# A change to a kernel

A Trainium2 kernel in Tile for eight cores. Each change is traced through the code before it is run; then its result is given, and at the end why.

## The inputs

From the reference program:

~~~python
D_MODEL = 1024
BATCH = 1
SEQ = 512
DEPTH = 1
GRID_W = 64
CTX_LEN = 256
N_BRANCH = 4
MIX_WIDTH = D_MODEL // N_BRANCH
POOL_WINDOWS = (2, 4, 8, 16)
POOL_GROUPS = len(POOL_WINDOWS)
FNET_GROUPS = 4
HYENA_ORDER = 2
HYENA_BANDS = 16
HYENA_POS_DIM = 1 + 2 * HYENA_BANDS
HYENA_FILTER_HIDDEN = 64
HYENA_DECAY_TARGET = 1e-2
HYENA_FAST_DECAY = 0.3
HYENA_SLOW_DECAY = 1.5
HYENA_DECAY_SHIFT = 0.05
SHORT_CONV = 3
NA_HEAD_DIM = 64
NA_HEADS = MIX_WIDTH // NA_HEAD_DIM
NA_WIN_H = 8
NA_WIN_W = 16
FFN_HIDDEN = 2816
EPS = 1e-6
NEG_INF = -1e30
POOL_OFF = 0
FNET_OFF = POOL_OFF + MIX_WIDTH
HYENA_OFF = FNET_OFF + MIX_WIDTH
NA_OFF = HYENA_OFF + 3 * MIX_WIDTH
GATE_OFF = NA_OFF + 3 * MIX_WIDTH
IN_WIDTH = GATE_OFF + N_BRANCH * D_MODEL
kernel_name = 'hybrid_pool_fnet_hyena_natten_dit_block'
~~~

The reference program's inputs, by name, type and shape, before any split over the cores:

~~~text
x: bfloat16 [1, 512, 1024]
c: bfloat16 [1, 1024]
ctx: bfloat16 [1, 256, 1024]
c_ctx: bfloat16 [1024]
w_mod: bfloat16 [1, 1024, 6144]
b_mod: bfloat16 [1, 6144]
norm1_g: bfloat16 [1, 1024]
norm2_g: bfloat16 [1, 1024]
w_in: bfloat16 [1, 1024, 6144]
pool_w: bfloat16 [1, 4, 64, 64]
pool_scale: bfloat16 [1, 256]
hyena_conv_w: bfloat16 [1, 3, 768]
hyena_conv_b: bfloat16 [1, 768]
hyena_filt_w1: bfloat16 [1, 33, 64]
hyena_filt_b1: bfloat16 [1, 64]
hyena_filt_w2: bfloat16 [1, 64, 64]
hyena_filt_b2: bfloat16 [1, 64]
hyena_filt_w3: bfloat16 [1, 64, 1024]
hyena_filt_b3: bfloat16 [1, 1024]
hyena_freq: bfloat16 [1, 64]
hyena_skip: bfloat16 [1, 2, 256]
na_rpb: bfloat16 [1, 4, 15, 31]
w_branch: bfloat16 [1, 4, 256, 1024]
w_out: bfloat16 [1, 1024, 1024]
ffn_w_up: bfloat16 [1, 1024, 5632]
ffn_conv_w: bfloat16 [1, 3, 2816]
ffn_conv_b: bfloat16 [1, 2816]
ffn_w_down: bfloat16 [1, 2816, 1024]
final_norm_g: bfloat16 [1024]
~~~

## The kernel

This version passes the check below. Parts that the changes do not touch are left out, as marked.

~~~python
import math
import ml_dtypes
import numpy as np
import concourse.bass as bass
from concourse import mybir
from concourse.libnrt import CoreAddress, get_dma_mask_from_physical
from concourse.replica_groups import logical_to_physical_core_id
BF = mybir.dt.bfloat16
F32 = mybir.dt.float32
AF = mybir.ActivationFunctionType
OP = mybir.AluOpType
ALL = ("core_a", "core_b", "hbm")
QUAD = ("core_a", "core_b")
D, L, C, EPS = 1024, 512, 256, 1e-6
FH = 2816
def input_shard_spec():
    return {
        "pool_w": (None, QUAD, None, "hbm"),
        "pool_scale": (None, ALL),
        "hyena_skip": (None, None, ALL),
        "na_rpb": (None, QUAD, None, None),
        "w_branch": (None, None, None, ALL),
        "w_out": (None, None, ALL),
        "ffn_w_down": (None, ALL, None),
        "ffn_conv_w": (None, None, ALL),
        "ffn_conv_b": (None, ALL),
    }
def _bf(a):
    return np.ascontiguousarray(np.asarray(a, np.float64).astype(np.float32)).astype(ml_dtypes.bfloat16)
def _f32(a):
    return np.ascontiguousarray(np.asarray(a, np.float64).astype(np.float32))
def _rows(a):
    n = a.shape[0] // 128
    return a.reshape(n, 128, a.shape[1]).transpose(1, 0, 2).reshape(128, -1)
def _tables():
# ... lines 36 to 56 left out
    for gi, w in enumerate(wins):
        P = np.zeros((L, L))
        for o in range(L):
            lo, hi = max(0, o - w // 2), min(L, o - w // 2 + w)
            P[lo:hi, o] = 1.0 / (hi - lo)
            P[o, o] -= 1.0
        pt[gi, :, 0] = P[0:128, 0:128]
# ... lines 64 to 72 left out
    sign = np.tile((-1.0) ** np.arange(128)[None, :, None], (8, 1, 1))
# ... lines 74 to 81 left out
    tabs["mask"] = _f32(np.tile(np.where(ok, 0.0, -1e30)[::-1], (2, 1)))
    tabs["flip"] = _bf(np.kron(np.eye(2), np.eye(64)[::-1]))
    return tabs
def kernel(tc, ins, outs):
    nc = tc.nc
    ET = mybir.EngineType
    with (
        tc.sbuf_pool(name="sb", bufs=1) as sb,
        tc.psum_pool(name="pmm", bufs=6) as pmm,
        tc.psum_pool(name="psc", bufs=1) as psc,
        tc.tile_pool(name="dr", bufs=1, space=bass.MemoryType.DRAM) as dr,
        tc.manual_schedule(engines={ET.PE, ET.Activation, ET.DVE, ET.Pool, ET.SP}),
    ):
        _body(tc, ins, outs, sb, pmm, psc, dr)
def _body(tc, ins, outs, sb, pmm, psc, dr):
    nc = tc.nc
    V, S, G, T = nc.vector, nc.scalar, nc.gpsimd, nc.tensor
    X = mybir.AxisListType.X
# ... lines 100 to 105 left out
    def mm():
        return pmm.tile([128, 512], F32, name="mm")
    def tpt():
        return mm()[:].bitcast(BF)
    def tile(shape, dt, name, tag=None):
        return sb.tile(shape, dt, name=name, tag=tag or name)
    dma = nc.sync.dma_start
    recent = []
    def big(dst, src, after=None):
        i = nc.sync.dma_start(dst, src)
        for d in [after] * (after is not None) + recent[-5:-4]:
            tc.add_manual_dep(
                i.ins, d.ins.name,
                mybir.DependencyInfo(mybir.DependencyClass.Sync, mybir.DependencyReason.DATA),
                reason="bulk loads in flight",
            )
        recent.append(i)
        return i
# ... lines 124 to 139 left out
    PIECES = ((0, 4), (4, 8)), ((0, 4), (4, 6), (6, 8))
    rse = [[tile([128, 8, 32 * (b - a)], BF, f"rse{hf}{a}") for a, b in PIECES[hf]] for hf in range(2)]
    xt = tile([128, 2, 4, 64], BF, "xt")
    xe = [tile([128, 8, 256], BF, f"xe{i}") for i in range(2)]
    ctt = tile([128, 2, 4, 32], BF, "ctt")
    cte = tile([128, 8, 256], BF, "cte")
    wb_in = ins["w_branch"][0]
    bufs = [*xe, mAe, cte, mBe, yPe, yFe, yHe, yNe, *mge, *x1e, *sqe, *x1r, *rse[0], *rse[1]]
    with tc.collective(replica_groups=[list(range(8))], shared_outs=[a[:] for a in bufs], sems=len(bufs) + 2) as cc:
        sems = list(cc.sems)
# ... lines 150 to 207 left out
        V.memset(fe[:], EPS)
        def bcast(dst, src, pat, acq):
            sem = sems.pop(0)
            n = cc.remote_dma_broadcast_einops(dst, src, remote_sem=sem, **pat)
            cc.wait_inc(sem, n, acquire=[acq])
        AG = dict(repeat="R p f -> S p R f")
        YP = dict(repeat="R p s f -> S (R p) s f")
        def warm(n, w=512):
            ps = mm()
            for _ in range(n):
                T.matmul(ps[:, 0:w], ones[:], wsrc[:, 0:w], start=True, stop=True)
# ... lines 219 to 247 left out
        after = V.tensor_copy(xt[:, 1], tv[1][:, :, 0:64])
        bcast(xe[0][:], xt[:, 0].rearrange("p k t -> p (k t)"), AG, xe[0][:])
        psA = mm()
        for j in range(2):
            for k in range(8):
                T.matmul(psA[:, 2 * j:2 * j + 2], wA[:, k, 128 * j:128 * j + 128], cact[:, k, :], start=k == 0, stop=k == 7)
        V.tensor_copy(mA[:], psA[:, 0:4])
        bcast(mAe[:], mA[:], AG, mAe[:])
        bcast(xe[1][:], xt[:, 1].rearrange("p k t -> p (k t)"), AG, xe[1][:])
        S.activation(tiny[:, 1:2], tiny[:, 0:1], AF.Sin)
        for s in range(2):
# ... lines 259 to 277 left out
        def load_gate(b):
            for q in range(2):
                big(Wg[:, 4 * q:4 * q + 4, b, :], win[:, 4 * q:4 * q + 4, bass.ds(pid * 128 + 2048 + 1024 * b, 128)])
        load_gate(0)
        I2P = 1.0 / (2 * math.pi)
        MAGIC = 1.5 * 2.0 ** 23
# ... lines 284 to 286 left out
        def sin_reduce(ps):
            S.activation(yn[:], ps, AF.Identity, bias=magic[:, 0:1])
            V.scalar_tensor_tensor(yn[:], yn[:], MAGIC, ps, OP.subtract, OP.subtract)
# ... lines 290 to 306 left out
        V.tensor_copy(ctt[:, 1], tv[1][:, :, 64:96])
        bcast(cte[:], ctt[:].rearrange("p h k t -> p (h k t)"), AG, cte[:])
        G.memset(h1[64:65, :], 1.0)
        G.memset(h2[64:65, :], 1.0)
# ... lines 311 to 315 left out
        rows = dr.tile([15, 127], BF, name="rows", addr_space="Local")
# ... lines 317 to 327 left out
        for h in range(2):
            dma(bias[64 * h:64 * h + 64], bass.AP(rv.tensor, rv.offset, [[1, 64], [127, 15], [1, 64]]))
        for h, lo in ((0, 0), (1, 64)):
            G.tensor_tensor(
                B2[64 * h:64 * h + 64, lo:lo + 960].rearrange("p (d c) -> p d c", d=15),
                bias[64 * h:64 * h + 64],
                mask[64 * h:64 * h + 64].unsqueeze(1).to_broadcast([64, 15, 64]),
# ... lines 335 to 358 left out
        def load_up(q, s, after=None):
            big(Wup[:, 4 * q:4 * q + 4, 352 * s:352 * s + 352], wup[:, 4 * q:4 * q + 4, bass.ds(pid * 352 + FH * s, 352)], after)
        load_up(0, 1)
        load_up(1, 1)
        MT = ((0, 128), (128, 128), (256, 96))
        hT = tile([128, 8, 512], BF, "hT", "t6")
        hcT = tile([128, 8, 256], BF, "hcT", "t5")
        def shift_scale(dst, src, k, w, eng):
            dv = dst[:, k, :].rearrange("p (r t) -> p r t", r=8)
            if eng is S:
                S.activation(dv, src, AF.Identity, bias=bX[:, k, w:w + 1], scale=aX[:, k, w:w + 1])
            else:
                V.tensor_scalar(dv, src, aX[:, k, w:w + 1], bX[:, k, w:w + 1], OP.mult, OP.add)
        for k in range(8):
            shift_scale(hT, xe[k // 4][:, :, 64 * (k % 4):64 * (k % 4) + 64], k, 0, S if k in (1, 5) else V)
        V.scalar_tensor_tensor(w1f[:], w1b[:], I2P, fqb[0:34], OP.mult, OP.mult)
        for j in range(3):
            V.tensor_scalar(dg[0:96, j, :], ident[0:96, 0:96], pc[0:96, 72 + j:73 + j], None, OP.mult)
        def proj(ps, lo, n):
            for k in range(8):
                T.matmul(ps, W1[:, k, lo:lo + n], hT[:, k, :], start=k == 0, stop=k == 7)
        gt = tile([128, 4, 512], BF, "gt", "t2")
        def gate(b, hf):
            ps = mm()
            hs = slice(256 * hf, 256 * hf + 256)
            for j in range(2):
                for k in range(8):
                    T.matmul(ps[:, 256 * j:256 * j + 256], Wg[:, k, b + j, :], hT[:, k, hs], start=k == 0, stop=k == 7)
                    if j and k == 7:
                        S.activation(gt[:, b:b + 2, hs], ps[:].rearrange("p (j t) -> p j t", j=2), AF.Tanh, scale=0.5)
                    yield
        def step(g, n):
            for _ in range(n):
                next(g)
        psH = mm()
        proj(psH[0:96, :], 0, 96)
        psc0 = psc.tile([128, 2, 512], F32, name="sc")
# ... lines 396 to 399 left out
        V.scalar_tensor_tensor(w2f[:], w2b[:], I2P, fqb[:], OP.mult, OP.mult)
        S.activation(h1[0:64, :], yn[:], AF.Sin, scale=-2 * math.pi)
        psQ = mm()
        proj(psQ[:], 224, 128)
        qT = tile([64, 256], BF, "qT")
        kT = tile([64, 512], BF, "kT")
        psC = mm()
        for i in range(4):
            for j in range(3):
# ... lines 409 to 418 left out
        sin_reduce(psc0[0:64, 1, :])
        S.activation(h2[0:64, :], yn[:], AF.Sin, scale=-2 * math.pi)
        psF0 = mm()
        proj(psF0[:], 96, 128)
        uPF = tile([128, 512], BF, "uPF")
        S.copy(uPF[:], psF0[:])
        psV = mm()
        for i in range(4):
            for k in range(8):
                T.matmul(psV[:, 64 * i:64 * i + 64], hT[:, k, 128 * i:128 * i + 128], W1[:, k, 352:416], start=k == 0, stop=k == 7)
        vn = tile([128, 6, 64], BF, "vn")
        S.copy(vn[:, 0:4, :], psV[:, 0:256].rearrange("p (i c) -> p i c", i=4))
        def ctx_cols(ks, eng):
            for k in ks:
                shift_scale(hcT, cte[:, :, 32 * k:32 * k + 32], k, 1, eng)
        ctx_cols(range(5), V)
        ps3 = mm()
        for i in range(4):
            T.matmul(ps3[:, 128 * i:128 * i + 128], h2[:, 128 * i:128 * i + 128], w3b[:].rearrange("k s c -> k (s c)"), start=True, stop=True)
# ... lines 438 to 440 left out
        hpm = tile([128, 4, 2, 2, 64], BF, "hpm")
        for n, op in enumerate((OP.add, OP.subtract)):
            V.tensor_tensor(hpm[:, :, n, 0].rearrange("p i (o c) -> p i o c", o=2), hr5[:, :, :, 0, :], hr5[:, :, :, 1, :], op)
        hf0 = hr5[0:1, 0, :, 0, :].unsqueeze(1).to_broadcast([1, 2, 2, 32])
        V.tensor_copy(hpm[0:1, 0, :, 0].rearrange("p s (o c) -> p s o c", o=2), hf0)
        V.tensor_scalar(hpm[:, :, :, 1], hpm[:, :, :, 0], sgn, None, OP.mult)
        psM = mm()
        for i in range(4):
            T.matmul(psM[:, 96 * i:96 * i + 96], uPF[:, 128 * i:128 * i + 128], Mx[:], start=True, stop=True)
# ... lines 450 to 453 left out
        ctx_cols(range(5, 8), S)
        S.activation(vm[:, :, 3::2], vm[:, :, 2::2], AF.Copy, scale=sgn)
        def conv_fwd(z):
            psZ = mm()
            for s, tab in enumerate((hA, hB)):
                for ft in range(2):
                    lo = s * 128 + ft * 64
                    for i in range(4):
                        T.matmul(psZ[:, lo:lo + 64], tab[:, i, 128 * ft:128 * ft + 128], z[:, i, :], start=i == 0, stop=i == 3)
            return psZ
        def conv_mul(psZ, o):
            p1 = tile([128, 2, 128], F32, f"p1{o}", "p1")
            p2 = tile([128, 2, 128], F32, f"p2{o}", "p2")
            zv = psZ[:, 0:256].rearrange("p (s f c) -> p s f c", s=2, f=4)
            for a, p in ((0, p1), (1, p2)):
                V.tensor_tensor(p[:].rearrange("p s (f c) -> p s f c", f=4), zv, Kt[:, a, :, 32 * o:32 * o + 32].unsqueeze(1).to_broadcast([128, 2, 4, 32]), OP.mult)
            Y = tile([128, 2, 128], BF, f"Y{o}")
            V.tensor_tensor(Y[:, 0], p1[:, 0], p2[:, 1], OP.add)
            V.tensor_tensor(Y[:, 1], p1[:, 1], p2[:, 0], OP.subtract)
            return Y
        def conv_inv(Y, gate, dst):
            psI = mm()
            for i in range(4):
                for s, tab in enumerate((hA, hB)):
                    for ft in range(2):
                        T.matmul(psI[:, 64 * i:64 * i + 64], tab[:, ft, 128 * i:128 * i + 128], Y[:, s, 64 * ft:64 * ft + 64], start=s == 0 and ft == 0, stop=s == 1 and ft == 1)
            V.tensor_tensor(zt[:], psI[:, 0:256].rearrange("p (i h c) -> p i h c", i=4, h=2), gate, OP.mult)
            V.tensor_tensor(dst, zt[:, :, 0], zt[:, :, 1], OP.add)
        zt = tile([128, 4, 2, 32], F32, "zt")
        psZ = conv_fwd(uz[:].rearrange("p i h c -> p i (h c)"))
        psP = mm()
        for j in range(4):
            blocks = [(j, 0 if j == 0 else (2 if j == 3 else 1))]
            if j > 0:
                blocks.append((j - 1, 3))
            if j < 3:
                blocks.append((j + 1, 4))
            for n, (i, b) in enumerate(blocks):
                T.matmul(psP[0:32, 128 * j:128 * j + 128], vm[:, i, 0], ptab[:, b, :], start=n == 0, stop=n == len(blocks) - 1)
        psn = mm()
        ha5 = ha[:].rearrange("p (i o d c) -> p i d o c", i=4, o=2, d=2)
        for i in range(4):
            for d in range(2):
                T.matmul(psn[:, 0:64], ones[:], ha5[:, i, d], start=i == 0 and d == 0, stop=i == 3 and d == 1)
        nm = tile([128, 2, 32], F32, "nm")
        rn = tile([128, 2, 32], F32, "rn")
        V.tensor_scalar(nm[:], psn[:, 0:64].rearrange("p (o c) -> p o c", o=2), EPS, None, OP.add)
        tap = tile([1, 2, 64], BF, "tap")
        V.tensor_tensor(tap[:].rearrange("p h (o c) -> p h o c", o=2), skb[:].unsqueeze(1).to_broadcast([1, 2, 2, 32]), nm[0:1].unsqueeze(1).to_broadcast([1, 2, 2, 32]), OP.mult)
        psK = mm()
        for s in (1, 0):
            for ft in range(2):
                lo = 256 * s + 128 * ft
                for i in range(4):
                    T.matmul(psK[:, lo:lo + 128], kCS[:, s, i, 128 * ft:128 * ft + 128], hpm[:, i, s].rearrange("p h c -> p (h c)"), start=i == 0, stop=s == 1 and i == 3)
                if s == 0:
                    T.matmul(psK[:, lo:lo + 128], ones[0:1, :], tap[:].rearrange("p h c -> p (h c)"), start=False, stop=True)
        V.reciprocal(rn[:], nm[:])
        xg = tile([128, 4, 2, 2, 32], F32, "xg")
# ... lines 513 to 516 left out
        Y = conv_mul(psZ, 0)
        psX = mm()
        for k in range(8):
            T.matmul(psX[0:64, 0:256], W1[:, k, 288:352], hcT[:, k, :], start=k == 0, stop=k == 7)
# ... lines 521 to 527 left out
        S.copy(psf[:], psv[:])
        S.activation(yP[:], psP[0:32, :], AF.Identity, scale=psf[:, 0:1])
        bcast(yPe[:], yP[:].rearrange_multi_partition("(p s) f -> p s f", s=2), YP, yPe[:])
        S.activation(tiny[:, 1:2], tiny[:, 0:1], AF.Exp)
        z1 = tile([128, 4, 2, 32], BF, "z1")
        z2 = tile([128, 4, 32], BF, "z2")
        PT = tile([128, 6, 256], BF, "PT")
        def scores(t):
            sc = psc.tile([128, 2, 512], F32, name="sc")
            T.matmul(sc[:, 0, :], qT[:, 128 * t:128 * t + 128], kT[:], start=True, stop=False)
            T.matmul(sc[:, 0, :], flip[:], B2[:, bass.ds(hinv * 256 + (3 - 2 * t) * 64, 512)], start=False, stop=True)
            T.matmul(sc[:, 1, 0:256], qT[:, 128 * t:128 * t + 128], kcT[:], start=True, stop=True)
            scf = sc[:].rearrange("p b n -> p (b n)")[:, 0:768]
            nmx = tile([128, 1], F32, f"nmx{t}")
            V.tensor_reduce(nmx[:], scf, X, OP.max, negate=True)
            Pb = tile([128, 768], BF, f"Pb{t}")
            sm = tile([128, 1], F32, f"sm{t}")
            S.activation(Pb[:], scf, AF.Exp, bias=nmx[:, 0:1], accum_out=sm[:])
            return Pb, sm
        def soft(t, Pb, sm):
            V.reciprocal(sm[:], sm[:])
            V.tensor_scalar(Pb[:], Pb[:], sm[:, 0:1], None, OP.mult)
        def turn(t, Pb, eng):
            tp = tpt()
            for i in range(6):
                T.transpose(tp[:, 128 * i:128 * i + 128], Pb[:, 128 * i:128 * i + 128], ident[:])
            (S.copy if eng is S else V.tensor_copy)(PT[:, :, 128 * t:128 * t + 128], tp[:, 0:768].rearrange("p (i q) -> p i q", i=6))
        Pb0, sm0 = scores(0)
        g = gate(0, 0)
# ... lines 557 to 562 left out
        Y = conv_mul(psZ, 1)
        Pb1, sm1 = scores(1)
        psF = mm()
        for j in range(2):
            for n, (tab, lo) in enumerate(((fC, 2), (fS, 4))):
                for i in range(4):
                    T.matmul(psF[:, 64 * j:64 * j + 64], tab[:, i, 128 * j:128 * j + 128], vm[:, i, lo:lo + 2].rearrange("p h c -> p (h c)"), start=n == 0 and i == 0, stop=n == 1 and i == 3)
        yf = tile([128, 4, 32], BF, "yf")
        S.copy(yf[:].rearrange("p (h j) c -> p h j c", h=2), psF[:, 0:128].rearrange("p (j h c) -> p h j c", j=2, h=2))
# ... lines 572 to 579 left out
        S.copy(yF[:], tpf[0:32, 0:512])
        bcast(yFe[:], yF[:].rearrange_multi_partition("(p s) f -> p s f", s=2), YP, yFe[:])
        step(g, 6)
        turn(1, Pb1, V)
# ... lines 584 to 586 left out
        S.copy(yH[:], tph[0:32, 0:512])
        bcast(yHe[:], yH[:].rearrange_multi_partition("(p s) f -> p s f", s=2), YP, yHe[:])
        step(g, 2)
        psO = mm()
        for i in range(6):
            T.matmul(psO[0:64, 0:256], vn[:, i, :], PT[:, i, :], start=i == 0, stop=i == 5)
        after = V.tensor_copy(yN[:], psO[0:64, 0:256])
        bcast(yNe[:], yN[:].rearrange_multi_partition("(p s) f -> p s f", s=4), YP, yNe[:])
        wout = tile([128, 8, 128], BF, "wout")
        for q in range(2):
            big(wout[:, 4 * q:4 * q + 4, :], ins["w_out"][0].rearrange("(k p) n -> p k n", p=128)[:, 4 * q:4 * q + 4, :], after)
        mbt = [tile([128, 4, 256], BF, f"mbt{hf}", ("t9", "t11")[hf]) for hf in range(2)]
        msum = [tile([128, 256], BF, f"msum{hf}") for hf in range(2)]
        def branch(hf, bs):
            hs = slice(256 * hf, 256 * hf + 256)
            pss = mm()
            for b in bs:
                ps = pss[:, 256 * (b - bs[0]):256 * (b - bs[0]) + 256]
                if b < 3:
                    ye = (yPe, yFe, yHe)[b]
                    for s in range(2):
                        T.matmul(ps, wbr[:, b, s, :], ye[:, s, hs], start=s == 0, stop=s == 1)
                else:
                    for s in range(4):
                        T.matmul(ps, wna[:, hf, s, :], yNe[:, s, :], start=s == 0, stop=s == 3)
            n = len(bs)
            m = mbt[hf]
            V.scalar_tensor_tensor(m[:, bs[0]:bs[0] + n, :], gt[:, bs[0]:bs[0] + n, hs], 1.0, pss[:, 0:256 * n].rearrange("p (b t) -> p b t", b=n), OP.add, OP.mult)
            if n == 2:
                V.tensor_tensor(msum[hf][:], m[:, 0, :], m[:, 1, :], OP.add)
            elif bs[0] == 2:
                V.tensor_tensor(msum[hf][:], msum[hf][:], m[:, 2, :], OP.add)
            else:
                V.tensor_tensor(mg[hf][:], msum[hf][:], m[:, 3, :], OP.add)
        branch(0, (0, 1))
        tpx = tpt()
        for i in range(4):
            T.transpose(tpx[:, 128 * i:128 * i + 128], xoc[:, i, :], ident[:])
        for m, (lo, n) in enumerate(MT):
            T.transpose(tpx[0:n, 512 + 4 * m:516 + 4 * m], prc[:, lo:lo + n], ident[0:4, 0:4])
        xoT = tile([128, 512], F32, "xoT")
        S.copy(xoT[:], tpx[:, 0:512])
        cw = tile([128, 3, 4], F32, "cw")
        V.memset(cw[:], 0.0)
        for m, (lo, n) in enumerate(MT):
            V.tensor_copy(cw[0:n, m, :], tpx[0:n, 512 + 4 * m:516 + 4 * m])
        psB = mm()
        for j in range(4):
            for k in range(8):
                T.matmul(psB[:, j:j + 1], wB[:, k, 128 * j:128 * j + 128], cact[:, k, 0:1], start=k == 0, stop=k == 7)
        V.tensor_copy(mB[:], psB[:, 0:4])
        bcast(mBe[:], mB[:], AG, mBe[:])
        def share_merged(hf):
            bcast(mge[hf][:], mg[hf][:], AG, mge[hf][:])
        modB = tile([128, 32], F32, "modB")
        sh2 = tile([128, 8], BF, "sh2")
        a2 = tile([128, 8], F32, "a2")
        g1h = tile([128, 8], F32, "g1h")
        g1o = tile([128, 1], F32, "g1o")
        a2o = tile([128, 1], F32, "a2o")
        ga2 = tile([128, 1], F32, "ga2")
        xoa = tile([128, 512], F32, "xoa", "t12")
        UT = [(352 + lo, n) for lo, n in MT] + [(lo, n) for lo, n in MT]
        def mod_b():
            after = V.tensor_tensor(modB[:], mBe[:].rearrange("p r j -> p (r j)"), bm[:, 16:48], OP.add)
            V.tensor_copy(sh2[:], modB[:, 8:16])
            V.tensor_copy(x1e[0][:, :, 256], modB[:, 8:16])
            V.scalar_tensor_tensor(a2[:], modB[:, 16:24], 1.0, n2, OP.add, OP.mult)
            V.tensor_scalar(a2[:], a2[:], 32.0, None, OP.mult)
            V.tensor_scalar(g1h[:], modB[:, 0:8], 0.5, None, OP.mult)
            V.tensor_copy(g1o[:], g1h[:, bass.ds(pid, 1)])
            V.tensor_copy(a2o[:], a2[:, bass.ds(pid, 1)])
            V.tensor_tensor(ga2[:], g1o[:], a2o[:], OP.mult)
            V.tensor_scalar(xoa[:], xoT[:], a2o[:, 0:1], None, OP.mult)
            load_up(0, 0, after)
            load_up(1, 0)
        def residual(hf):
            ps = mm()
            hs = slice(256 * hf, 256 * hf + 256)
            for k in range(8):
                T.matmul(ps[:, 0:256], wout[:, k, :], mge[hf][:, k, :], start=k == 0, stop=k == 7)
            V.scalar_tensor_tensor(xs[hf][:], ps[:, 0:256], ga2[:, 0:1], xoa[:, hs], OP.mult, OP.add)
            dst = x1e[hf][:, :, 0:256]
            bcast(dst, xs[hf][:], AG, dst)
            V.scalar_tensor_tensor(x1b[hf][:], ps[:, 0:256], g1o[:, 0:1], xoT[:, hs], OP.mult, OP.add)
            sqx = tile([128, 256], BF, f"sqx{hf}")
            V.tensor_tensor(sqx[:], x1b[hf][:], x1b[hf][:], OP.mult)
            return ps, sqx
        def squares(hf, ps, sqx):
            for t in range(2):
                T.matmul(ps[:, 256 + t:257 + t], sqx[:, 128 * t:128 * t + 128], ones[:, 0:1], start=True, stop=True)
            (V.tensor_copy if hf else S.copy)(sq1[hf][:], ps[:, 256:258])
            bcast(sqe[hf][:], sq1[hf][:], AG, sqe[hf][:])
        def own_x1(hf):
            src = x1b[hf][:].rearrange("p (s t) -> p s t", s=8)
            bcast(x1r[hf][:], src, dict(rearrange="R p S f -> S p R f"), x1r[hf][:])
        psb = []
        def shift_up(ms):
            if not psb:
                psb.append(mm())
            for m in ms:
                lo, n = UT[m]
                for k in range(8):
                    T.matmul(psb[0][0:n, m:m + 1], Wup[:, k, lo:lo + n], sh2[:, k:k + 1], start=k == 0, stop=k == 7)
        branch(0, (2,))
        g = gate(0, 1)
        step(g, 3)
        branch(0, (3,))
        share_merged(0)
        step(g, 13)
        mod_b()
        branch(1, (0, 1))
        g = gate(2, 1)
        step(g, 6)
        p0, sqx0 = residual(0)
        step(g, 10)
        branch(1, (2,))
        branch(1, (3,))
        squares(0, p0, sqx0)
        share_merged(1)
        S.activation(tiny[:, 1:2], tiny[:, 0:1], AF.Silu)
        shift_up(range(3))
        fb = tile([128, 6], F32, "fb")
        V.memset(fb[:], 0.0)
        for lo, n in ((0, 128), (2, 96)):
            w = 2 if n == 128 else 1
            V.tensor_copy(fb[0:n, lo:lo + w], psb[0][0:n, lo:lo + w])
        cb = tile([128, 3], F32, "cb")
        V.tensor_reduce(cb[:], cw[:, :, 0:3], X, OP.add)
        V.tensor_tensor(cb[:], cb[:], fb[:, 0:3], OP.mult)
        V.tensor_tensor(cb[:], cb[:], cw[:, :, 3], OP.add)
        gp = tile([128, 3, 514], BF, "gp", "t3")
        for e in (0, 513):
            V.tensor_scalar(gp[:, :, e], fb[:, 0:3], -1.0, None, OP.mult)
        r2 = tile([128, 512], F32, "r2", "t13")
        act = tile([128, 3, 512], BF, "act", "t4")
        sg = tile([128, 3, 512], BF, "sg", "t5")
        cu = tile([128, 6, 512], BF, "cu", "t7")
        ct = tile([128, 3, 512], BF, "ct", "t8")
        rc = tile([128, 2, 2], F32, "rc")
        rd = tile([128, 2, 128], BF, "rd")
        def rstd(hf):
            V.tensor_reduce(rc[:, hf], sqe[hf][:].rearrange("p r t -> p t r"), X, OP.add)
            done = V.tensor_scalar(rc[:, hf], rc[:, hf], D * EPS, None, OP.add)
            G.tensor_tensor(rc[:, hf], rc[:, hf], mhalf[:].to_broadcast([128, 2]), OP.pow)
            return done
        def rdiag(hf):
            V.tensor_tensor(rd[:], ident[:].unsqueeze(1).to_broadcast([128, 2, 128]), rc[:, hf].unsqueeze(2).to_broadcast([128, 2, 128]), OP.mult)
        def rspread(hf):
            ps = mm()
            hs = slice(256 * hf, 256 * hf + 256)
            T.matmul(ps[:, 256:512], ones[:], rd[:].rearrange("p t c -> p (t c)"), start=True, stop=True)
            S.copy(r2[:, hs], ps[:, 256:512])
        def up(hf, m):
            lo, n = UT[m]
            ps = mm()
            w = 256 + (hf == 0 and m >= 3)
            for k in range(8):
                T.matmul(ps[0:n, 0:w], Wup[:, k, lo:lo + n], x1e[hf][:, k, 0:w], start=k == 0, stop=k == 7)
            return ps
        def span(hf):
            return ((0, 254), (256, 512))[hf]
        def g_norm(hf, m, ps):
            n = UT[m][1]
            hs = slice(256 * hf, 256 * hf + 256)
            a, b = span(hf)
            V.tensor_tensor(gp[0:n, m, 1 + hs.start:1 + hs.stop], ps[0:n, 0:256], r2[0:n, hs], OP.mult)
            S.activation(cu[0:n, m, a:b], gp[0:n, m, a:b], AF.Copy, scale=cw[0:n, m, 0:1])
            S.activation(ct[0:n, m, a:b], gp[0:n, m, a + 2:b + 2], AF.Copy, scale=cw[0:n, m, 2:3])
        def g_conv(hf, m):
            n = UT[m][1]
            a, b = span(hf)
            c1 = cu[0:n, m, a:b]
            V.scalar_tensor_tensor(c1, gp[0:n, m, a + 1:b + 1], cw[0:n, m, 1:2], c1, OP.mult, OP.add)
            V.tensor_tensor(c1, c1, ct[0:n, m, a:b], OP.add)
        def silu(hf, m):
            n = UT[m][1]
            a, b = span(hf)
            S.activation(sg[0:n, m, a:b], cu[0:n, m, a:b], AF.Silu, bias=cb[0:n, m:m + 1])
        def after_u(hf, m, ps):
            n = UT[m][1]
            hs = slice(256 * hf, 256 * hf + 256)
            V.tensor_tensor(cu[0:n, m, hs], ps[0:n, 0:256], r2[0:n, hs], OP.mult)
            if hf == 0:
                V.tensor_copy(fb[0:n, m:m + 1], ps[0:n, 256:257])
        def glu_pool(m, a, b):
            n = UT[m][1]
            u = cu[0:n, 3 + m, a:b]
            G.tensor_tensor(u, u, fb[0:n, 3 + m:4 + m].to_broadcast([n, b - a]), OP.add)
            G.tensor_tensor(act[0:n, m, a:b], u, sg[0:n, m, a:b], OP.mult)
        def glu(m, a, b):
            n = UT[m][1]
            V.scalar_tensor_tensor(act[0:n, m, a:b], cu[0:n, 3 + m, a:b], fb[0:n, 3 + m:4 + m], sg[0:n, m, a:b], OP.add, OP.mult)
        g0 = [up(0, 0)]
        after = rstd(0)
        Wdn = tile([128, 3, 1024], BF, "Wdn", "t1")
        for m, (lo, n) in enumerate(MT):
            big(Wdn[0:n, m, :], ins["ffn_w_down"][0, lo:lo + n, :], after)
        g0 += [up(0, 1)]
        rdiag(0)
        g0 += [up(0, 2)]
        rspread(0)
        e0 = tile([128, 3, 2], F32, "e0")
        e1 = tile([128, 3, 2], F32, "e1")
        e2 = tile([128, 3, 2], F32, "e2")
        se = tile([128, 3, 2], F32, "se")
        ue = tile([128, 3, 2], F32, "ue")
        def tap(dst, k):
            V.tensor_tensor(dst[:], gp[:, :, 254 + k:256 + k], cw[:, :, k:k + 1].to_broadcast([128, 3, 2]), OP.mult)
        def edge_own():
            tap(e0, 0)
            tap(e1, 1)
            V.tensor_tensor(e0[:], e0[:], e1[:], OP.add)
            V.tensor_tensor(e0[:], e0[:], cb[:].unsqueeze(2).to_broadcast([128, 3, 2]), OP.add)
        def edge_next():
            tap(e2, 2)
            V.tensor_tensor(e0[:], e0[:], e2[:], OP.add)
            S.activation(se[:], e0[:], AF.Silu)
        V.memset(gp[96:128, 2, 254:258], 0.0)
        V.memset(cu[96:128, 5, 254:256], 0.0)
        g_norm(0, 0, g0[0])
        g_norm(0, 1, g0[1])
        p1, sqx1 = residual(1)
        u0 = [up(0, 3)]
        g_norm(0, 2, g0[2])
        g_conv(0, 0)
        silu(0, 0)
        u0 += [up(0, 4)]
        squares(1, p1, sqx1)
        own_x1(0)
        own_x1(1)
        g_conv(0, 1)
        silu(0, 1)
        rstd(1)
        after_u(0, 3, u0[0])
        edge_own()
        u0 += [up(0, 5)]
        rdiag(1)
        g_conv(0, 2)
        g1 = [up(1, 0), up(1, 1)]
        rspread(1)
        silu(0, 2)
        g_norm(1, 0, g1[0])
        after_u(0, 4, u0[1])
        g_norm(1, 1, g1[1])
        after_u(0, 5, u0[2])
        g1 += [up(1, 2)]
        for m in range(3):
            glu_pool(m, 0, 254)
        V.tensor_tensor(ue[:], cu[:, 3:6, 254:256], fb[:, 3:6].unsqueeze(2).to_broadcast([128, 3, 2]), OP.add)
        g_norm(1, 2, g1[2])
        edge_next()
        g_conv(1, 0)
        silu(1, 0)
        V.tensor_tensor(act[:, :, 254:256], ue[:], se[:], OP.mult)
        u1 = [up(1, 3), up(1, 4), up(1, 5)]
        after_u(1, 3, u1[0])
        glu_pool(0, 256, 512)
        g_conv(1, 1)
        silu(1, 1)
        after_u(1, 4, u1[1])
        glu_pool(1, 256, 512)
        g_conv(1, 2)
        silu(1, 2)
        rsb = tile([128, 2, 8, 8, 32], BF, "rsb", "t6")
        def down(hf):
            hs = slice(256 * hf, 256 * hf + 256)
            for q in range(4):
                pss = [mm(), mm()] if hf else [mm()] * 2
                for j in range(2):
                    dt = 2 * q + j
                    for m, (lo, n) in enumerate(MT):
                        T.matmul(pss[j][:, 256 * j:256 * j + 256], Wdn[0:n, m, 128 * dt:128 * dt + 128], act[0:n, m, hs], start=m == 0, stop=m == 2)
                for j in range(2):
                    dt = 2 * q + j
                    src = pss[j][:, 256 * j:256 * j + 256].rearrange("p (s t) -> p s t", s=8)
                    if j and q or not hf and q < 3:
                        S.activation(rsb[:, hf, :, dt, :], src, AF.Copy, scale=modB[:, 24 + dt:25 + dt])
                    else:
                        V.tensor_scalar(rsb[:, hf, :, dt, :], src, modB[:, 24 + dt:25 + dt], None, OP.mult)
                for i, (a, b) in enumerate(PIECES[hf]):
                    if b == 2 * q + 2:
                        src = rsb[:, hf, :, a:b, :].rearrange("p s j t -> p s (j t)")
                        bcast(rse[hf][i][:], src, dict(rearrange="R p S f -> S p R f"), rse[hf][i][:])
        after_u(1, 5, u1[2])
        glu(2, 256, 512)
        down(0)
        S.activation(tiny[:, 1:2], tiny[:, 0:1], AF.Sqrt)
        down(1)
        xf = [tile([128, 2, 128], BF, f"xf{i}") for i in range(2)]
        sq2 = [tile([128, 8, 32, 4], BF, f"sq2{i}") for i in range(2)]
        r3 = [tile([128, 2], F32, f"r3{i}") for i in range(2)]
        pss = [[mm() for _ in PIECES[hf]] for hf in range(2)]
        pqo = [mm() for _ in range(4)]
        pq, po = pqo[0::2], pqo[1::2]
        fgb = fg.rearrange("p (q j) -> p j q", j=2).unsqueeze(2).to_broadcast([128, 2, 32, 4])
        def perm(a):
            return a[:].rearrange("p j (t q) -> p j t q", q=4)
        def total(hf, i):
            a, b = PIECES[hf][i]
            ps = pss[hf][i][:, 32 * a:32 * b]
            T.matmul(ps, ident[:], x1r[hf][:, a:b, :].rearrange("p r t -> p (r t)"), start=True, stop=False)
            for r in range(8):
                T.matmul(ps, ident[:], rse[hf][i][:, r, :], start=False, stop=r == 7)
        def square(hf, i):
            a, b = PIECES[hf][i]
            ps = pss[hf][i]
            S.activation(sq2[hf][:, a:b].rearrange("p d t q -> p (d t) q"), ps[:, 32 * a:32 * b].unsqueeze(2).to_broadcast([128, 32 * (b - a), 4]), AF.Square)
        def scale(hf, i):
            a, b = PIECES[hf][i]
            ps = pss[hf][i]
            qs = slice(a // 2, b // 2)
            V.tensor_tensor(perm(xf[hf])[:, :, :, qs], ps[:, 0:256].rearrange("p (q j t) -> p j t q", q=4, j=2)[:, :, :, qs], fgb[:, :, :, qs], OP.mult)
        def sq_sum(hf, i):
            for d in range(*PIECES[hf][i]):
                T.matmul(pq[hf][:, 0:1], sq2[hf][:, d].rearrange("p t q -> p (t q)"), ones[:, 0:1], start=d == 0, stop=d == 7)
        def finish(hf):
            for j in range(2):
                T.matmul(po[hf][:, 128 * j:128 * j + 128], xf[hf][:, j], ident[:], start=True, stop=True)
            S.activation(r3[hf][:, 1:2], pq[hf][:, 0:1], AF.Sqrt, scale=1.0 / D, bias=fe[:, 0:1])
            V.reciprocal(r3[hf][:, 1:2], r3[hf][:, 1:2])
            V.tensor_scalar(oge[hf][:, 0], po[hf][:, 0:256], r3[hf][:, 1:2], None, OP.mult)
        oge = mge
        for i in range(2):
            total(0, i)
            square(0, i)
            scale(0, i)
        total(1, 0)
        sq_sum(0, 0)
        total(1, 1)
        sq_sum(0, 1)
        square(1, 0)
        scale(1, 0)
        finish(0)
        square(1, 1)
        scale(1, 1)
        total(1, 2)
        square(1, 2)
        scale(1, 2)
        for i in range(3):
            sq_sum(1, i)
        finish(1)
        rows = [out[0, 256 * hf:256 * hf + 256].rearrange("(r t) (q f) -> (t q) r f", r=8, q=4) for hf in range(2)]
        for hf in range(2):
            dma(rows[hf][:, 0], oge[hf][:, 0])
        osem = [sems.pop(), sems.pop()]
        for arm in tc.SwitchCoreId([mybir.EngineType.Pool], n=128):
            r = arm.logical % 8
            root = logical_to_physical_core_id(arm.logical - r, 0)
            def engines(k):
                return get_dma_mask_from_physical(logical_to_physical_core_id(arm.logical - r + k, 0), root)
            for hf in range(2):
                if r:
                    to = CoreAddress.from_physical(root)
                    cc.remote_dma(oge[hf][:, r], oge[hf][:, 0], remote_sem=osem[hf], pid=to.pnc, routing_id=to.rid, dma_engine_mask=engines(r))
                else:
                    cc.wait_inc(osem[hf], sum(engines(k).bit_count() for k in range(1, 8)), acquire=[oge[hf][:]])
    for hf in range(2):
        dma(rows[hf][:, 1:8], oge[hf][:, 1:8])
~~~

## The check

Each version is built for the chip and then run in the instruction-level simulator with its race detector on. The run must end, and the outputs must be finite and agree with the reference within bounds. A version can fail by a data race, a semaphore race, a deadlock, NaN or inf, wrong values, a read of memory that it has not written, or a refusal by the build. The simulator fills memory that was never written with NaN and refuses most reads of bytes that still belong to an earlier tile. Tile gives a tile its slot at its first write; tiles of one tag take their slots in the order in which the code first writes them, while other ready work may be reordered; a deadlock over slots is found when the kernel is built. The race detector takes semaphore waits and drains, with what follows from them, as order. Queue order serves between TensorE's matmuls and transposes, except in the row-tile case below; on another engine it does not order a compute instruction's write after an earlier compute instruction's read, whatever the distance. It also counts as data races, when nothing orders them, two engines on one PSUM bank and 32-partition quadrant, reads included; two matmuls from different row tiles of one tiling mode into one bank and quadrant; and two Pool instructions in which different Q7 cores both read or both write the same 16 partitions, the cores being counted from each operand's start partition. A wait on an engine's compute instruction covers its earlier compute instructions. Most reads of SBUF or PSUM bytes last written under another tensor's name are refused, padding included.

## Change 1, to the kernel above

~~~diff
--- before.py
+++ after.py
@@ -786,6 +786,26 @@
         rdiag(0)
         g0 += [up(0, 2)]
         rspread(0)
+        rsb = tile([128, 2, 8, 8, 32], BF, "rsb", "t6")
+        dps = {}
+        def down(hf, q):
+            hs = slice(256 * hf, 256 * hf + 256)
+            dps[hf, q] = pss = [mm(), mm()] if hf else [mm()] * 2
+            for j in range(2):
+                dt = 2 * q + j
+                for m, (lo, n) in enumerate(MT):
+                    T.matmul(pss[j][:, 256 * j:256 * j + 256], Wdn[0:n, m, 128 * dt:128 * dt + 128], act[0:n, m, hs], start=m == 0, stop=m == 2)
+        def down_out(hf, q, j, eng):
+            dt = 2 * q + j
+            src = dps[hf, q][j][:, 256 * j:256 * j + 256].rearrange("p (s t) -> p s t", s=8)
+            if eng is S:
+                S.activation(rsb[:, hf, :, dt, :], src, AF.Copy, scale=modB[:, 24 + dt:25 + dt])
+            else:
+                V.tensor_scalar(rsb[:, hf, :, dt, :], src, modB[:, 24 + dt:25 + dt], None, OP.mult)
+        def down_share(hf, i):
+            a, b = PIECES[hf][i]
+            src = rsb[:, hf, :, a:b, :].rearrange("p s j t -> p s (j t)")
+            bcast(rse[hf][i][:], src, dict(rearrange="R p S f -> S p R f"), rse[hf][i][:])
         e0 = tile([128, 3, 2], F32, "e0")
         e1 = tile([128, 3, 2], F32, "e1")
         e2 = tile([128, 3, 2], F32, "e2")
@@ -843,36 +863,35 @@
         after_u(1, 3, u1[0])
         glu_pool(0, 256, 512)
         g_conv(1, 1)
+        down(0, 0)
+        after_u(1, 4, u1[1])
+        g_conv(1, 2)
+        down_out(0, 0, 0, S)
+        down_out(0, 0, 1, S)
+        down(0, 1)
         silu(1, 1)
-        after_u(1, 4, u1[1])
         glu_pool(1, 256, 512)
-        g_conv(1, 2)
         silu(1, 2)
-        rsb = tile([128, 2, 8, 8, 32], BF, "rsb", "t6")
-        def down(hf):
-            hs = slice(256 * hf, 256 * hf + 256)
-            for q in range(4):
-                pss = [mm(), mm()] if hf else [mm()] * 2
-                for j in range(2):
-                    dt = 2 * q + j
-                    for m, (lo, n) in enumerate(MT):
-                        T.matmul(pss[j][:, 256 * j:256 * j + 256], Wdn[0:n, m, 128 * dt:128 * dt + 128], act[0:n, m, hs], start=m == 0, stop=m == 2)
-                for j in range(2):
-                    dt = 2 * q + j
-                    src = pss[j][:, 256 * j:256 * j + 256].rearrange("p (s t) -> p s t", s=8)
-                    if j and q or not hf and q < 3:
-                        S.activation(rsb[:, hf, :, dt, :], src, AF.Copy, scale=modB[:, 24 + dt:25 + dt])
-                    else:
-                        V.tensor_scalar(rsb[:, hf, :, dt, :], src, modB[:, 24 + dt:25 + dt], None, OP.mult)
-                for i, (a, b) in enumerate(PIECES[hf]):
-                    if b == 2 * q + 2:
-                        src = rsb[:, hf, :, a:b, :].rearrange("p s j t -> p s (j t)")
-                        bcast(rse[hf][i][:], src, dict(rearrange="R p S f -> S p R f"), rse[hf][i][:])
+        down(0, 2)
+        down_out(0, 1, 0, S)
         after_u(1, 5, u1[2])
+        down_out(0, 1, 1, V)
+        down_out(0, 2, 0, S)
         glu(2, 256, 512)
-        down(0)
+        down_share(0, 0)
+        down(0, 3)
+        down_out(0, 2, 1, V)
+        down_out(0, 3, 0, V)
+        down_out(0, 3, 1, S)
+        down_share(0, 1)
         S.activation(tiny[:, 1:2], tiny[:, 0:1], AF.Sqrt)
-        down(1)
+        for q in range(4):
+            down(1, q)
+            down_out(1, q, 0, V)
+            down_out(1, q, 1, S if q else V)
+            for i, (a, b) in enumerate(PIECES[1]):
+                if b == 2 * q + 2:
+                    down_share(1, i)
         xf = [tile([128, 2, 128], BF, f"xf{i}") for i in range(2)]
         sq2 = [tile([128, 8, 32, 4], BF, f"sq2{i}") for i in range(2)]
         r3 = [tile([128, 2], F32, f"r3{i}") for i in range(2)]
~~~

### Trace

1. The diff, hunk by hunk.
 - Hunk 1: `rsb` (tag "t6") and a dict `dps` appear before `e0`; `down(hf)` is split into `down(hf, q)` (PE, "mm" tiles), `down_out` (PSUM to `rsb`, S or V) and `down_share` (`bcast` of `rsb` into `rse[hf][i]`, one semaphore).
 - Hunk 2a: `down(0, 0)` follows `g_conv(1, 1)`; then `after_u(1, 4)`, `g_conv(1, 2)`, two `down_out` on S, `down(0, 1)`, and only then `silu(1, 1)`, `glu_pool(1, 256, 512)`, `silu(1, 2)`.
 - Hunk 2b: `down(0, 2)` and `down(0, 3)` are interleaved with `after_u(1, 5)`, `glu(2, 256, 512)`, the remaining `down_out` calls and the two shares.
 - Hunk 2c: a body-level loop over `q` does half 1.

2. Do the new functions find their names? `Wdn`, `MT`, `act`, `modB`, `PIECES`, `rse` and `bcast` are bound before any call. `dps[hf, q] = pss = ...` makes `pss` local, apart from the later body list. The new body loop rebinds `q`, `i`, `a`, `b`; the printed functions called afterwards (`total`, `square`, `scale`, `sq_sum`, `finish`) take or bind their own. This closes.

3. Does the early `down(0, 0)` read an unwritten `act`? It reads `act[0:n, m, 0:256]`. Columns 0 to 253 come from `glu_pool(m, 0, 254)` for m = 0, 1, 2; columns 254 and 255 from `V.tensor_tensor(act[:, :, 254:256], ue[:], se[:], OP.mult)`. Both stand before `u1 = [up(1, 3), ...]`, so before the matmul in the code, and Tile draws the read-after-write edges from Pool and V to PE. For m = 2 only rows 0 to 95 are read, and these are written. The later writes of half 1 go to columns 256 to 511 and do not overlap these reads.

4. Do the moved half-1 steps keep producers before consumers? `silu(1, 1)` reads `cu[.., 1, 256:512]` after `g_conv(1, 1)`. `glu_pool(1, 256, 512)` reads `sg[.., 1]` after `silu(1, 1)` and `cu[.., 4]` after `after_u(1, 4, u1[1])`. `silu(1, 2)` follows `g_conv(1, 2)`. `glu(2, 256, 512)` needs `after_u(1, 5)` and `silu(1, 2)`, both above it. `down(1, 0)` follows all three writers of `act[.., 256:512]`. No consumer has passed its producer.

5. Do the six "mm" slots suffice under the manual order? First writes near the change run: up(1,0), up(1,1), the rspread(1) tile, up(1,2), up(1,3), up(1,4), up(1,5), d00, d01, d02, d03, then pairs for half 1.
 - At d00 the unread tiles are u1[1] and u1[2]; with d00 that makes three.
 - At d02, `down_out(0, 0, *)` is already in the code above, so u1[2], d01 and d02 are live: three.
 - At d03, u1[2] has been read and d01 too: d02 and d03.
 - Half 1 has two tiles per q, both read before the next pair.
 Under strict rotation, d00 waits for up(1,1), d02 for up(1,2), d03 for up(1,3), and the first pair for up(1,4) and up(1,5). The reader of each stands earlier in the code, so every slot wait points backwards. The last trip, q = 3, hands the same tile sequence to the tail as before. That `dps` holds references is no hazard by this file: `g0`, `u0` and `psb` likewise hold tiles long after their last use, while a tile's release depends on its accessors.

6. Can S and V now meet in one bank? Half 0 uses `[mm()] * 2`, so j = 0 and j = 1 share a bank. `down_out(0, 1, 0, S)` pairs with `down_out(0, 1, 1, V)`, likewise q = 2, and q = 3 is V then S. The Trainium skill states that two engines on one bank and quadrant collide, reads included, even on disjoint columns. Tile's bank tracking serialises any same-bank pair of engines within one tensor, and each pair is one tile. The edges run S to V for q = 1, S to V for q = 2, V to S for q = 3, all in code order. V has `after_u(1, 5)` before its q = 1 read, which depends only on up(1,5) and `r2`, so no cycle arises. Half 1 uses two tiles, hence two banks. It closes.

7. Are the accumulations intact? In one shared bank, j = 0 runs m = 0, 1, 2 to its end before j = 1 opens with `start`. The Trainium skill says such a start clears bits, not data, so the finished columns 0 to 255 survive. PE order is d0q whole before the next tile; nothing interleaves two open groups.

8. Does the earlier `rsb` take bytes still in use? Its slot is given at first write, now `down_out(0, 0, 0, S)`. `rsb` is 2·8·8·32·2 = 8192 bytes per partition, the same as `hT` on "t6". The printed readers of `hT` end with `gate(2, 1)`, far earlier, and no printed "t6" tile begins between the old and the new first write. Tile releases the slot from those PE reads.

9. Are the shares complete when sent? `down_share(0, 0)` sends dt 0 to 3: dt 0, 1, 2 by S and dt 3 by V, all above it. `down_share(0, 1)` sends dt 4 (S), 5 (V), 6 (V), 7 (S), all above. Half 1 sends (0, 4) after q = 1, (4, 6) after q = 2 and (6, 8) after q = 3. `sems.pop(0)` is still called for rse[0][0], rse[0][1], rse[1][0], [1][1], [1][2], so each semaphore keeps its buffer. Both half-1 `glu_pool` calls precede the first share, so even a receive wait on Pool would hold back no compute needed before sending.

10. Are operands and engines legal? V and S read fp32 PSUM and write bf16 SBUF with a [128, 1] fp32 scalar, both allowed by the Trainium skill; Pool gets no PSUM operand. For half 1 the engines match the old condition: q = 0 gives V, V; later q gives V, S. The `Copy` calls between Silu calls need no special table, since the Trainium skill says cheap functions are in every set.

11. The change reorders independent work and rebalances engines; values stay the same formulas. The riskiest new access is S and V reading one bank in q = 1 and q = 2 of half 0; each pair lies within the one tile from `[mm()] * 2`, which Tile serialises in code order. No fault was found, so a pass is forecast.

Verdict before the run: it passes the check (chance of passing: 93 in 100).

### Result

The version passed the check.

## Why change 1 passed

A near version read memory that it had not written, or went out of bounds:

~~~text
concourse.bass_interp.WorkerFailure: Worker process crashed during simulation: 1 (exit code 1), 2 (exit code 1), 3 (exit code 1), 4 (exit code 1), 5 (exit code 1), 6 (exit code 1), 7 (exit code 1), 8 (exit code 1)
Worker 1 raised RuntimeError: Attempt to read data for sbuf tensor sg_1040 (id: 159) accessed memory that's potentially conflicting with
- hcT_390 (line 111, id: 102)
(The other workers' errors are in this exception's `raised`, and on stderr.)
~~~

From that version to this one:

~~~diff
--- before.py
+++ after.py
@@ -866,5 +866,4 @@
         down(0, 0)
         after_u(1, 4, u1[1])
-        glu_pool(1, 256, 512)
         g_conv(1, 2)
         down_out(0, 0, 0, S)
@@ -872,4 +871,5 @@
         down(0, 1)
         silu(1, 1)
+        glu_pool(1, 256, 512)
         silu(1, 2)
         down(0, 2)
~~~

The easiest break is the order of half-1 gating for m = 1. `glu_pool` reads `sg[0:n, m, a:b]` in its second Pool instruction, and only `silu(hf, m)` writes those elements. Change 1 moves `silu(1, 1)` below `down(0, 1)`, so `glu_pool(1, 256, 512)` had to move below it too.

In the near version it stood after `after_u(1, 4, u1[1])`, ahead of `silu(1, 1)`. At that point `sg[:, 1, 256:512]`, bytes 1536 to 2047 of each partition of `sg`, had not been written. `sg` and `hcT` share tag "t5" in a pool with `bufs=1`. `hcT` is 4096 bytes per partition and `sg` 3072, so those bytes still held `hcT`. The message names this pair: a read of `sg_1040` conflicting with `hcT_390`. Tile orders a read after writes already traced; a write that comes later in the code cannot feed it.

Here `silu(1, 1)` immediately precedes `glu_pool(1, 256, 512)`, so Tile draws the Activation-to-Pool edge. The refusal of bytes written under another tensor's name is a rule of the check, shown in the message. The missing value is also a data fault: the near order would multiply by stale bytes on a chip (not run).

The trace in hindsight. Step 4 decided it: it places `silu(1, 1)` before the Pool read of `sg[.., 1]`, exactly the order that the near version lacked. The last step ranked the shared PSUM bank of half 0 as the riskiest access instead; that pair closes as step 6 says. The slot count of step 5 recounts: from up(1, 0), d00 is the eighth tile and, under the strict rotation that step 5 assumes, takes the slot of up(1, 1). The simulator pass settles, for the check only, the open doubts over slots, the early `rsb`, and the S and V reads of one bank. Step 8 rested on printed "t6" users only, with earlier lines left out.

To carry over. When a change delays a producer such as `silu` to fill engine time, check every consumer of each slice, here the Pool product in `glu_pool`, and see that it still comes after the write in the code, since Tile orders a read only after writes already traced.
